# A change to a kernel

A Trainium2 kernel in raw Bass. Each change is traced through the code before it is run; then its result is given, and at the end why.

## The inputs

From the reference program:

~~~python
D_MODEL = 1024
BATCH = 1
SEQ = 512
DEPTH = 2
HEAD_DIM = 64
H_A = D_MODEL // HEAD_DIM
KV_A = 4
G_A = H_A // KV_A
WINDOW_A = 128
BLOCK_A = 128
H_B = D_MODEL // HEAD_DIM
DILATED_GROUPS = ((128, 1), (512, 4), (2048, 16))
N_GROUPS_B = len(DILATED_GROUPS)
BLOCK_B = 64
D_FF = -(-8 * D_MODEL // (3 * 256)) * 256
RMS_EPS = 1e-6
NEG = -1e30
CTX_LEN = 256
GRID_W = 64
F_GROUPS = 4
F_GROUP_DIM = D_MODEL // 16
F_WIDTH = F_GROUPS * F_GROUP_DIM
G_HEADS = 4
G_HEAD_DIM = D_MODEL // 16
G_WIDTH = G_HEADS * G_HEAD_DIM
CHUNK = 128
A_HEADS = 8
A_NOPE = D_MODEL // 16
A_ROPE = D_MODEL // 32
A_V = D_MODEL // 16
A_QK = A_NOPE + A_ROPE
A_WIDTH = A_HEADS * A_V
Q_LORA = D_MODEL // 4
KV_LORA = D_MODEL // 8
MIX_WIDTH = F_WIDTH + G_WIDTH + A_WIDTH
IN_WIDTH = 2 * F_WIDTH + 3 * G_WIDTH + Q_LORA + KV_LORA + A_ROPE + A_WIDTH
ROPE_BASE = 10000.0
EPS = 1e-6
Q_BLOCK = 128
_drawn_inputs = setup_inputs
def setup_inputs(seed=0):
    out = dict(first_inputs(seed))
    for name, value in second_inputs(seed + 1).items():
        if name != "x":
            out[name + "_2"] = value
    return out
def setup_inputs(seed=0):
    import zlib
    import numpy as np
    out = dict(_drawn_inputs(seed))
    spreads = {}
    factors = {'norm_mix': 4.547,
     'sink_a': 4.811,
     'norm_final': 2.728,
     'ctx_2': 8.0,
     'c_ctx_2': 3.093,
     'b_mod_2': 5.935,
     'norm_g_2': 7.586,
     'g_ln_g_2': 8.0,
     'g_bs_2': 8.0,
     'q_a_g_2': 8.0,
     'w_uq_2': 3.103,
     'kv_a_g_2': 8.0,
     'q_norm_g_2': 8.0,
     'k_norm_g_2': 8.0}
    for name, (base, spread) in spreads.items():
        noise = np.random.default_rng([zlib.crc32(name.encode()), seed]).standard_normal(out[name].shape)
        drawn = base * np.exp(spread * noise) if base else spread * noise
        out[name] = __import__('jax').numpy.asarray(drawn.astype(out[name].dtype))
    for name, factor in factors.items():
        out[name] = (out[name] * factor).astype(out[name].dtype)
    return out
~~~

## The kernel

This version passes the check below. Parts that the changes do not touch are left out, as marked.

~~~python
import numpy as np
from concourse import bass, mybir
from concourse.alu_op_type import AluOpType as ALU
F32 = mybir.dt.float32
F32R = mybir.dt.float32r
ACT = mybir.ActivationFunctionType
AX = mybir.AxisListType
P = 128
D_MODEL = 1024
KT = D_MODEL // P
SEQ = 512
TT = SEQ // P
CTX = 256
# ... lines 14 to 16 left out
HD = 64
D_FF = 2816
FT = D_FF // P
WIN = 128
DIL = 4
MT = 3 * KT
A_HEADS, A_NOPE, A_ROPE, A_V = 8, 64, 32, 64
A_QK = A_NOPE + A_ROPE
BIG = 1e32
RING = 4
LEAD = 3
MROWS = 5
def stream_plan():
# ... lines 30 to 38 stand in the diff
    s += [("down", 0, j) for j in range(FT)]
    for p in range(8):
        for g in range(3):
            s += [("bq", g, p), ("bk", g, p), ("bv", g, p), ("mod", *mod.pop(0))]
    s += [("ob", t) for t in range(KT)]
# ... lines 44 to 56 left out
def natural(ap):
# ... lines 58 to 62 left out
class Core:
    def __init__(self, nc, io, V_):
        self.nc, self.io, self.V_ = nc, io, V_
        self.T, self.V, self.A, self.G, self.S = nc.tensor, nc.vector, nc.scalar, nc.gpsimd, nc.sync
        sb = self.sb
        self.ps = nc.alloc_psum_tensor("ps", [P, 8, 512], F32)
        off = (nc.sbuf_base + 31) // 32 * 32
        self.w_lo = nc.alloc_sbuf_tensor("w_lo", [P, RING, 1024], F32R)
# ... lines 71 to 74 left out
        self.ident = sb("ident", [P, P])
# ... lines 76 to 79 left out
        self.modraw = [sb(f"modraw{l}", [P, MT * 4]) for l in range(2)]
        self.modv = sb("modv", [P, 2, MT, 2])
        self.amul = sb("amul", [P, 2, KT, 2])
        self.r_tok = sb("r_tok", [P, 3, NT])
        self.RB1 = sb("RB1", [P, SEQ])
        self.RB = sb("RB", [P, ALLT])
# ... lines 86 to 89 left out
        self.w_low = nc.alloc_semaphore("w_low")
        self.w_used = nc.alloc_semaphore("w_used")
        self.d_const = nc.alloc_semaphore("d_const")
        self.d_x = [nc.alloc_semaphore(f"d_x{i}") for i in range(4)]
        self.d_y = nc.alloc_semaphore("d_y")
        self.d_out = nc.alloc_semaphore("d_out")
        self.ones_set = nc.alloc_semaphore("ones_set")
        self.c_high = nc.alloc_semaphore("c_high")
        self.c_low = nc.alloc_semaphore("c_low")
# ... lines 99 to 102 left out
        self.inverted = Count(nc, "inverted")
# ... lines 104 to 109 left out
    def ctx(self, name, shape, dt=F32):
        size = int(np.prod(shape[1:])) * 4
        t = self.nc.alloc_sbuf_tensor_at(name, shape, dt, offset=self.offset)
        self.offset += (size + 31) // 32 * 32
        return t
    def vcol(self, name, i=0):
        return self.vec[:, self.V_[name] + i * KT:self.V_[name] + (i + 1) * KT]
    def flat(self, bank, start, n):
        return self.ps[:, :, :].rearrange("p b n -> p (b n)")[:, bank * 512 + start:bank * 512 + start + n]
    def split_high(self, n):
        if n < NB:
# ... lines 121 to 135 stand in the diff
    def feat_chunk(self, n, out, h, ks):
        wh, wl = self.weights(n, KT)
        for k in ks:
            ins = self.mm3(out, wh[:, k, :], wl[:, k, :], h[0][:, k, :], h[1][:, k, :], k == 0, k == KT - 1)
        return ins
    def mod_chunk(self, n, out, ks):
        wh, wl = self.weights(n, KT)
        for k in ks:
            self.T.matmul(out[:, 0:4], wh[:, k, :], self.c4[:, k, :], start=k == 0, stop=False)
            ins = self.T.matmul(out[:, 0:2], wl[:, k, :], self.c4[:, k, 0:2], start=False, stop=k == KT - 1)
        return ins
    def sum_rows(self, bank, src, start, stop):
        return self.T.matmul(self.flat(bank, 0, src.shape[-1]), self.ones[:, :], src, start=start, stop=stop)
class Count:
    def __init__(self, nc, name):
        self.h = nc.alloc_semaphore(name)
# ... lines 152 to 156 left out
def sync_stream(c):
    S, w = c.S, c.io["wstream"]
    for n in range(NB):
        if n >= RING:
            S.wait_ge(c.w_used, n + 1 - RING)
# ... lines 162 to 168 left out
class Begin:
# ... lines 170 to 184 left out
    def tensor(self):
        c = self.c
        T = c.T
        T.wait_ge(c.ones_set, 1)
        T.wait_ge(c.d_const, 48)
        for k in range(2 * KT):
            T.wait_ge(c.squared.h, self.sq0 + k + 1)
            src = c.sq[:, k % 2, 0:SEQ] if k < KT else c.sq[:, k % 2, 0:CTX]
            c.sum_rows(0 if k < KT else 2, src, k % KT == 0, k % KT == KT - 1).then_inc(c.summed.h, 1)
        T.wait_ge(c.c_low, 1)
        T.wait_ge(c.h_low.h, self.hl0 + KT)
        T.wait_ge(c.rooted.h, self.st0 + 2)
    def vector(self):
        c, h = self.c, self.h
        V, gain = c.V, c.vcol("norm_mix", 0)
# ... lines 200 to 215 left out
        A, gain, cv = c.A, c.vcol("norm_mix", 0), c.V_["c"]
# ... lines 217 to 241 left out
        self.c, self.n0, self.nb, self.act, self.order = c, n0, nb, act, order
        self.h, self.gain, self.norder = h, gain, norder
        self.banks, self.late_at = banks, late_at
# ... lines 245 to 254 left out
        c, (ah, al) = self.c, self.act
        T = c.T
# ... lines 257 to 298 left out
        V = c.V
# ... lines 300 to 331 left out
        A = c.A
# ... lines 333 to 360 left out
        V, RB1, r12 = c.V, c.RB1[:, :], c.RB[:, 0:SEQ]
# ... lines 362 to 370 left out
        A, r12 = c.A, c.RB[:, 0:SEQ]
# ... lines 372 to 376 left out
        V, RB1 = c.V, c.RB1[:, :]
# ... lines 378 to 383 left out
class Units:
# ... lines 385 to 387 left out
        sem = lambda what: c.nc.alloc_semaphore(name + what)
        self.scored, self.turned, self.summed_v, self.out_turned = sem("scored"), sem("turned"), sem("summed_v"), sem("out_turned")
        self.biased, self.out_normed, self.out_low = sem("biased"), sem("out_normed"), sem("out_low")
        self.exped, self.copied, self.out_high = sem("exped"), sem("copied"), sem("out_high")
        self.sink_in, self.sink_exped = sem("sink_in"), sem("sink_exped")
        self.evacuated, self.mod_out, self.bias_made = sem("evacuated"), sem("mod_out"), sem("bias_made")
        self.v_made, self.v_turned, self.d_tables = sem("v_made"), sem("v_turned"), sem("d_tables")
        self.prob = [c.ctx(name + f"prob{i}", [P, width]) for i in range(2)]
        self.probT = [c.ctx(name + f"probT{i}", [P, width]) for i in range(2)]
        self.nm = [c.ctx(name + f"nm{i}", [P, 8]) for i in range(2)]
        self.den = [c.ctx(name + f"den{i}", [P, 8]) for i in range(2)]
        self.tmp8 = c.ctx(name + "tmp8", [P, 8])
        self.osb = c.ctx(name + "osb", [P, 512])
    def score(self, u, pieces):
        T = self.c.T
        if u >= self.nbuf:
            T.wait_ge(self.biased, u - self.nbuf + 1)
        for start, width, q, k in pieces:
            ins = T.matmul(self.c.flat(self.s_bank + u % self.nbuf, start, width), q, k, start=True, stop=True)
        ins.then_inc(self.scored, 1)
    def bias_and_max(self, u, n, bias):
        c = self.c
        c.V.wait_ge(self.scored, u + 1)
        if u >= 2:
            c.V.wait_ge(self.turned, u - 1)
        c.V.tensor_tensor_reduce(self.prob[u % 2][:, 0:n], c.flat(self.s_bank + u % self.nbuf, 0, n), bias,
                                 -(HD ** -0.5), 3e38, ALU.add, ALU.min,
                                 self.nm[u // 8 % 2][:, u % 8:u % 8 + 1]).then_inc(self.biased, 1)
    def exp(self, u, n):
        A, par, s = self.c.A, u // 8 % 2, u % 8
        A.wait_ge(self.biased, u + 1)
        A.activation(self.prob[u % 2][:, 0:n], self.prob[u % 2][:, 0:n], ACT.Exp, bias=self.nm[par][:, s:s + 1],
                     scale=-1.0, accum_out=self.den[par][:, s:s + 1]).then_inc(self.exped, 1)
    def turn_probs(self, u, n):
        c = self.c
        c.T.wait_ge(self.exped, u + 1)
        if u >= self.nbuf:
            c.T.wait_ge(self.copied, u - self.nbuf + 1)
        for k in range(n // P):
            ins = c.T.transpose(c.flat(self.t_bank + u % self.nbuf, k * P, P), self.prob[u % 2][:, k * P:(k + 1) * P],
                                c.ident[:, :])
        ins.then_inc(self.turned, 1)
    def copy_probs(self, u, n):
        c = self.c
        c.A.wait_ge(self.turned, u + 1)
        if u >= 2:
            c.A.wait_ge(self.summed_v, u - 1)
        c.A.activation(self.probT[u % 2][:, 0:n], c.flat(self.t_bank + u % self.nbuf, 0, n),
                       ACT.Copy).then_inc(self.copied, 1)
    def values(self, u, vs, col):
        c = self.c
        c.T.wait_ge(self.copied, u + 1)
        if u % 8 == 0 and u:
            c.T.wait_ge(self.out_normed, u // 8)
        for k, v in enumerate(vs):
            ins = c.T.matmul(c.flat(self.o_bank, col, HD), self.probT[u % 2][:, k * P:(k + 1) * P], v,
                             start=k == 0, stop=k == len(vs) - 1)
        ins.then_inc(self.summed_v, 1)
    def norm_out(self, tile, sink, spread):
        c, par = self.c, tile % 2
        V = c.V
# ... lines 449 to 459 left out
        V.tensor_tensor(self.osb[:, :].rearrange("p (u d) -> p u d", u=8),
                        c.flat(self.o_bank, 0, 512).rearrange("p (u d) -> p u d", u=8),
                        spread(self.den[par][:, :]), ALU.mult).then_inc(self.out_normed, 1)
    def exp_sinks(self, tile):
        c = self.c
        c.A.wait_ge(self.sink_in, tile + 1)
        c.A.activation(self.tmp8[:, :], self.tmp8[:, :], ACT.Exp).then_inc(self.sink_exped, 1)
    def turn_out(self, tile):
        c = self.c
        c.T.wait_ge(self.out_normed, tile + 1)
        if tile:
            c.T.wait_ge(self.out_low, tile)
        for b in range(4):
            ins = c.T.transpose(c.flat(self.ot_bank, b * P, P), self.osb[:, b * P:(b + 1) * P], c.ident[:, :])
        ins.then_inc(self.out_turned, 1)
    def write_high(self, tile, dst):
        c = self.c
        c.A.wait_ge(self.out_turned, tile + 1)
        c.A.activation(dst[:, tile * 512:(tile + 1) * 512], c.flat(self.ot_bank, 0, 512),
                       ACT.Copy).then_inc(self.out_high, 1)
    def write_low(self, tile, dst, hi):
        c = self.c
        c.V.wait_ge(self.out_high, tile + 1)
        cols = slice(tile * 512, (tile + 1) * 512)
        c.V.tensor_tensor(dst[:, cols], c.flat(self.ot_bank, 0, 512), hi[:, cols].bitcast(F32),
                          ALU.subtract).then_inc(self.out_low, 1)
    def turn_values(self, vT, bank, count):
        c = self.c
        c.T.wait_ge(self.v_made, count)
        for t in range(TT):
# ... lines 490 to 639 stand in the diff
        self.c, self.n0, self.h, self.ah, self.al, self.x_done = c, n0, h, ah, al, x_done
        self.dist = c.ctx("dist1", [P, DIL * self.NK])
        self.bias = [c.ctx(f"bias1_{i}", [P, self.NK]) for i in range(2)]
        self.qT = [[c.ctx(f"dqT{i}{g}", [P, SEQ]) for g in range(3)] for i in range(2)]
        self.kT = [[c.ctx(f"dkT{i}{g}", [P, SEQ]) for g in range(3)] for i in range(2)]
        self.vS = [[c.ctx(f"dvS{i}{g}", [P, DIL, P]) for g in range(3)] for i in range(2)]
        self.at = Units(c, "da_", 1, self.NK, 64)
        self.vT = c.ctx("dvT", [P, SEQ])
        self.pb = (6, 7)
    def project(self, j, s):
        c, at, n = self.c, self.at, self.n0 + 12 * j + s
        T, bank = c.T, self.pb[s % 2]
        T.wait_ge(c.w_low, n + 1)
        i = 12 * j + s - 2
        if i >= 0 and i % 4 == 3:
            T.wait_ge(at.mod_out, i // 4 + 1)
        elif i >= 0:
            T.wait_ge(at.evacuated, i // 4 * 3 + i % 4 + 1)
        if s % 4 == 3:
            c.mod_chunk(n, c.ps[:, bank, :], range(KT)).then_inc(c.w_used, 1)
            at.turn_values(self.vT, self.pb[(s - 1) % 2], j * 3 + s // 4 + 1)
        else:
            c.feat_chunk(n, c.ps[:, bank, :], self.h, range(KT)).then_inc(c.w_used, 1)
    def attend(self, tile, s):
        at, par, base = self.at, tile % 2, tile * 8
        q, k, v = self.qT[par], self.kT[par], self.vS[par]
        if s == 0:
            self.c.T.wait_ge(at.evacuated, tile * 9 + 9)
        if s < 8:
            e, r = s // 4, s % 4
            rows, own = slice(HD * e, HD * e + HD), slice(r * P, (r + 1) * P)
# ... lines 671 to 675 left out
        if 2 <= s <= 9:
            e, r = (s - 2) // 4, (s - 2) % 4
            cols = slice(HD * e, HD * e + HD)
# ... lines 679 to 682 left out
    def tensor(self):
        for j in range(9):
            for s in range(12):
                if j < 8:
                    self.project(j, s)
                if j:
                    self.attend(j - 1, s)
    def vector(self):
        c, at = self.c, self.at
        V = c.V
        for j in range(9):
            tile, par = j - 1, j % 2
            for s in range(12):
                g, what = s // 4, s % 4
# ... lines 697 to 700 left out
                elif j < 8:
                    V.wait_ge(c.w_used, self.n0 + j * 12 + s + 1)
                    src = c.ps[:, self.pb[s % 2], :]
                    if what == 2:
                        V.tensor_tensor(self.vT[:, :], src, c.RB[:, 0:SEQ], ALU.mult).then_inc(at.v_made, 1)
                    else:
                        dst = (self.qT, self.kT)[what][par][g]
# ... lines 708 to 716 left out
    def make_bias(self, tile, s):
        c, at, u = self.c, self.at, tile * 8 + s
        if u >= 2:
            c.A.wait_ge(at.biased, u - 1)
        c.A.activation(self.bias[s % 2][:, :], self.dist[:, s % 4 * self.NK:(s % 4 + 1) * self.NK], ACT.Copy,
                       scale=c.slope[:, 16 + tile * 2 + s // 4:17 + tile * 2 + s // 4]).then_inc(at.bias_made, 1)
    def scalar(self):
        c, at = self.c, self.at
        A = c.A
# ... lines 726 to 756 left out
        self.c, self.n0, self.h, self.mod = c, n0, h, mod
# ... lines 758 to 761 left out
        sem = lambda what: c.nc.alloc_semaphore(name + what)
# ... lines 763 to 775 left out
        T = c.T
# ... lines 777 to 804 left out
        V, rb = c.V, c.RB[:, 0:SEQ]
# ... lines 806 to 821 left out
        A = c.A
# ... lines 823 to 847 left out
    def last(self):
        self.c.T.wait_ge(self.m_low, FT)
def vector_modulation(c, rows_out):
    V, vec, V_ = c.V, c.vec, c.V_
# ... lines 852 to 869 left out
ROWS = (("cq", 0), ("cq", 1), ("ckv", 0), ("gg", 0), ("gg", 1), ("gu", 0), ("gu", 1), ("fg", 0), ("fg", 1),
        ("ag", 0), ("ag", 1), ("ag", 2), ("ag", 3))
class Layer:
    def __init__(self, c, l, n0, sems, final):
        self.c, self.l, self.n0, self.final, self.e = c, l, n0, final, sems
# ... lines 875 to 880 left out
        L = f"l{l}_"
# ... lines 882 to 901 left out
        after = c.offset
# ... lines 903 to 913 left out
        at = lambda name, shape, off, dt=F32: nc.alloc_sbuf_tensor_at(L + name, shape, dt, offset=off)
# ... lines 915 to 923 left out
        self.kT = c.ctx(L + "kT", [A_QK, A_HEADS, ALLT])
        self.qT = c.ctx(L + "qT", [A_QK, A_HEADS, ALLT])
        self.vS = c.ctx(L + "vS", [P, NT, A_HEADS * A_V])
        stage2 = c.offset
        sem = lambda what: nc.alloc_semaphore(L + what)
# ... lines 929 to 972 left out
        A = c.A
        for sem, some in ((self.d_s2, self.loads2), (self.d_s1, self.loads)):
# ... lines 975 to 984 left out
        V = c.V
# ... lines 986 to 1004 left out
        for lo, n, cond, _ in self.parts:
# ... lines 1006 to 1010 left out
        c, e, n0 = self.c, self.e, self.n0
        T, ps = c.T, c.ps
# ... lines 1013 to 1025 left out
        for lo, nn in ((0, SEQ), (SEQ, CTX)):
# ... lines 1027 to 1031 left out
        for i, (what, kk) in enumerate(ROWS):
# ... lines 1033 to 1063 left out
        T, bank, tiles = c.T, 0 if i < 2 else 1, self.width(ROWS[i][0]) // P
# ... lines 1065 to 1072 left out
        c, e, n0 = self.c, self.e, self.n0
        A = c.A
# ... lines 1075 to 1082 left out
        for i, (what, kk) in enumerate(ROWS):
# ... lines 1084 to 1114 left out
        c, e, n0, nt = self.c, self.e, self.n0, self.nt
        V, st, ng = c.V, self.st, self.nt * 4
# ... lines 1117 to 1138 left out
        for kk in range(2):
# ... lines 1140 to 1145 left out
        V, st, ng, gains, gcol = c.V, self.st, self.nt * 4, self.gains, self.gcol
# ... lines 1147 to 1171 left out
        T, ps, tm = c.T, c.ps, self.tm
# ... lines 1173 to 1215 left out
        V = c.V
# ... lines 1217 to 1239 left out
        A = c.A
# ... lines 1241 to 1260 left out
        T, ps = c.T, c.ps
# ... lines 1262 to 1290 left out
        A, ps = c.A, c.ps
# ... lines 1292 to 1333 left out
        V = c.V
# ... lines 1335 to 1345 left out
        V, (what, t) = c.V, self.jobs[i]
# ... lines 1347 to 1370 left out
        T, n = c.T, self.n0 + 18
# ... lines 1372 to 1389 left out
        V = c.V
# ... lines 1391 to 1410 left out
        A = c.A
# ... lines 1412 to 1423 left out
    def tensor(self):
        self.tensor_in()
        self.tensor_mix()
        self.tensor_heads()
        self.c.T.wait_ge(self.e.copied_out.h, self.co0 + self.nj)
        for j in self.joints:
            j.tensor()
        self.tensor_out()
# ... lines 1432 to 1461 left out
        self.projected, self.evacuated, self.job_squared = count("projected"), count("heads_evacuated"), count("job_squared")
        self.job_summed, self.job_rooted, self.finished = count("job_summed"), count("job_rooted"), count("finished")
        self.heads_turned, self.copied_out = count("heads_turned"), count("copied_out")
        self.queries, self.exped, self.out_high = count("j_queries"), count("j_exped"), count("j_out_high")
        self.maxed, self.copied, self.out_normed = count("j_maxed"), count("j_copied"), count("j_out_normed")
        self.gated, self.out_low = count("j_gated"), count("j_out_low")
        self.scored, self.turned = count("j_scored"), count("j_turned")
        self.summed_v, self.out_turned = count("j_summed_v"), count("j_out_turned")
class Joint:
    def __init__(self, layer, t0, nqb, nk, k0):
        self.y, self.c, self.e = layer, layer.c, layer.e
        self.t0, self.nqb, self.nk, self.k0 = t0, nqb, nk, k0
        c, e, spare = self.c, self.e, layer.spare
        L, units, top = f"j{layer.l}{t0}_", 8 * nqb, c.offset
        at = lambda name, off: c.nc.alloc_sbuf_tensor_at(L + name, [P, nk], F32, offset=off)
        self.qc = c.ctx(L + "qc", [A_QK, A_HEADS, P])
        self.prob = [at(f"prob{i}", spare + i * ALLT * 4) for i in range(2)]
        self.probT = [at("probT0", spare + 2 * ALLT * 4)[:, :], c.sq[:, 0, 0:nk]]
        self.nm = c.ctx(L + "nm", [P, A_HEADS])
        self.den = c.ctx(L + "den", [P, A_HEADS])
        self.rden = c.ctx(L + "rden", [P, A_HEADS])
        self.osb = c.ctx(L + "osb", [P, 512])
# ... lines 1484 to 1491 left out
    def turn_probs(self, u):
        c, e = self.c, self.e
        c.T.wait_ge(e.exped.h, self.ex0 + u + 1)
        if u:
            c.T.wait_ge(e.copied.h, self.cp0 + u)
        for k in range(self.nk // P):
            ins = c.T.transpose(c.flat(4, k * P, P), self.prob[u % 2][:, k * P:(k + 1) * P], c.ident[:, :])
        ins.then_inc(e.turned.h, 1)
    def sum_values(self, u):
        c, e, s, b = self.c, self.e, u % 8, u // 8
        c.T.wait_ge(e.copied.h, self.cp0 + u + 1)
        if s == 0 and b:
            c.T.wait_ge(e.out_normed.h, self.on0 + b)
        n = self.nk // P
        for k in range(n):
            ins = c.T.matmul(c.ps[:, 6, s * A_V:(s + 1) * A_V], self.probT[u % 2][:, k * P:(k + 1) * P],
                             self.y.vS[:, self.k0 // P + k, s * A_V:(s + 1) * A_V], start=k == 0, stop=k == n - 1)
        ins.then_inc(e.summed_v.h, 1)
    def tensor(self):
        c, e = self.c, self.e
        T = c.T
        cut = [(0, min(self.nk, 512))] + ([(512, self.nk - 512)] if self.nk > 512 else [])
# ... lines 1514 to 1536 left out
    def copy_probs(self, u):
        c, e = self.c, self.e
        c.V.wait_ge(e.turned.h, self.tr0 + u + 1)
        if u >= 2:
            c.V.wait_ge(e.summed_v.h, self.pv0 + u - 1)
        c.V.tensor_copy(self.probT[u % 2][:, 0:self.nk], c.flat(4, 0, self.nk)).then_inc(e.copied.h, 1)
    def vector(self):
        c, e, y = self.c, self.e, self.y
        V = c.V
        by_head = lambda ap: ap.rearrange("p (h d) -> p h d", h=A_HEADS)
        gt = c.sq[:, 1, 0:512].rearrange("p (f n) -> p f n", f=4)
        for u in range(self.units + 6):
# ... lines 1549 to 1568 left out
            if s == 5 and b:
                V.wait_ge(e.out_high.h, self.hi0 + b)
                V.tensor_tensor(y.m_lo[:, 4:8, self.cols(b - 1)], gt, y.m_hi[:, 4:8, self.cols(b - 1)].bitcast(F32),
                                ALU.subtract).then_inc(e.out_low.h, 1)
    def scalar(self):
        c, e, y = self.c, self.e, self.y
        A = c.A
        gt = c.sq[:, 1, 0:512].rearrange("p (f n) -> p f n", f=4)
        for u in range(self.units + 4):
            b, s = u // 8, u % 8
            if u < self.units:
                if s == 0:
                    if b:
                        A.wait_ge(e.scored.h, self.sc0 + u)
                    A.activation(self.qc[:, :, :], y.qT[:, :, self.cols(b)], ACT.Copy).then_inc(e.queries.h, 1)
                A.wait_ge(e.maxed.h, self.mx0 + u + 1)
                if u >= 2:
                    A.wait_ge(e.turned.h, self.tr0 + u - 1)
                A.activation(self.prob[u % 2][:, :], c.flat((0, 2)[u % 2], 0, self.nk), ACT.Exp, bias=self.nm[:, s:s + 1],
                             accum_out=self.den[:, s:s + 1]).then_inc(e.exped.h, 1)
            if s == 3 and b:
                A.wait_ge(e.gated.h, self.ga0 + b)
                A.activation(y.m_hi[:, 4:8, self.cols(b - 1)], gt, ACT.Copy).then_inc(e.out_high.h, 1)
        A.wait_ge(e.out_low.h, self.lo0 + self.nqb)
def build(nc, io, V_):
    c = Core(nc, io, V_)
    T, S = c.T, c.S
    h = (c.ctx("h_hi", [P, KT, SEQ], F32R), c.ctx("h_lo", [P, KT, SEQ], F32R))
    begin = Begin(c, h)
    body = c.offset
    ah, al = c.ctx("a_hi", [P, KT * SEQ], F32R), c.ctx("a_lo", [P, KT * SEQ], F32R)
# ... lines 1600 to 1606 stand in the diff
    n += 2 * FT
    f_banks = (0, 1, 6, 7, 2, 3, 4, 5)
    f0_out = OutProjection(c, n, FT, (f0.mh, f0.ml), natural, h, c.vcol("norm_mix", 1), residues, f_banks, 4)
    n += FT
# ... lines 1611 to 1627 left out
    assert n + 52 == NB
    begin.sync()
    sync_stream(c)
    S.wait_ge(c.x_added.h, c.x_added.n)
    S.dma_start(io["out"], c.x[:, :, :]).then_inc(c.d_out, 16)
    S.wait_ge(c.d_out, 16)
# ... lines 1634 to 1640 stand in the diff
    da_out.tensor(da.free_banks, da.written, lambda: None)
    f1.tensor()
    f1_out.tensor(f1.begin, f1.late, f1.last)
    l0.tensor()
    l1.tensor()
# ... lines 1646 to 1670 left out
def shape_constants():
# ... lines 1672 to 1674 left out
    dist0 = np.where(rel <= WIN, -rel, -BIG)
    t = 4 * j[:, None]
    keys = np.concatenate([DIL * np.arange(P) + r for r in range(DIL)])
    cols = []
# ... lines 1679 to 1700 left out
    half = A_ROPE // 2
# ... lines 1702 to 1712 left out
def lay_out(x):
    g = {n: np.asarray(v) for n, v in x.items()}
    colblk = lambda w, t: w[:, t * P:(t + 1) * P].reshape(KT, P, P).transpose(1, 0, 2).reshape(P, 1024)
# ... lines 1716 to 1718 left out
    wa = g["w_qkv_a"][0]
    waq, wak, wav = wa[:, :1024][:, qa], wa[:, 1024:1280], wa[:, 1280:1536]
# ... lines 1721 to 1723 left out
    o = dict(f=0, fg=256, gu=512, gv=768, gg=1024, cq=1280, ckv=1536, kr=1664, ag=1696)
    tokcols = np.concatenate([np.arange(256), np.arange(o["gv"], o["gv"] + 256)])
    feat = np.concatenate([np.arange(o[nme], o[nme] + w) for nme, w in
                           (("cq", 256), ("ckv", 128), ("gg", 256), ("gu", 256), ("fg", 256), ("ag", 512))])
    blocks = []
    for kind, *w in PLAN:
# ... lines 1730 to 1736 stand in the diff
            b = colblk(g["w_mod_2"][w[0]], w[1])
        elif kind == "modrow":
            first = (MT - 4 * MROWS + 4 * w[0]) * P
            b = g["w_mod_2"][1][w[1] * 2 * P:(w[1] + 1) * 2 * P, first:first + 4 * P]
            b = b.reshape(2, P, 4 * P).transpose(1, 0, 2).reshape(P, 1024)
        elif kind == "oa":
# ... lines 1743 to 1766 left out
    def add(name, a):
# ... lines 1768 to 1793 left out
def kernel(**inputs):
# ... lines 1795 to 1798 left out
    io = {n: nc.dram_tensor("in_" + n, a.shape, F32, kind="ExternalInput").ap() for n, a in arr.items()}
    io["out"] = nc.dram_tensor("out", (P, KT, SEQ), F32, kind="ExternalOutput").ap()
# ... lines 1801 to 1804 left out
~~~

## The check

Each version is built for the chip and then run in the instruction-level simulator with its race detector on. The run must end, and the outputs must be finite and agree with the reference within bounds. A version can fail by a data race, a semaphore race, a deadlock, NaN or inf, wrong values, a read of memory that it has not written, or a refusal by the build. The simulator fills memory that was never written with NaN and refuses most reads of bytes that still belong to an earlier tile.

## Change 1, to the kernel above

~~~diff
--- before.py
+++ after.py
@@ -30,9 +30,9 @@
     s = []
     mod = [(0, t) for t in range(MT)]
     mod1 = [(1, t) for t in range(MT)]
-    for m in range(2):
-        s += [("ak", m), ("av", m)] + [("aq", 4 * m + i) for i in range(4)]
-        s += [("mod", *mod1.pop(0)) for _ in range(2)]
+    s += [("ak", 0), ("av", 0), ("av", 1)] + [("aq", i) for i in range(4)]
+    s += [("ak", 1)] + [("aq", i) for i in range(4, 8)]
+    s += [("mod", *mod1.pop(0)) for _ in range(4)]
     s += [("oa", t) for t in range(KT)]
     for j in range(FT):
         s += [("gate", 0, j), ("up", 0, j)]
@@ -121,15 +121,15 @@
             self.A.wait_ge(self.landed[n % RING], 16 * (n // RING + 1))
             self.A.activation(self.w_hi[:, n % RING, :], self.w_raw[:, n % RING, :],
                               ACT.Copy).then_inc(self.w_high, 1)
-    def mm3(self, out, wh, wl, ah, al, start, stop, w_is_lhs=True):
-        T = self.T
+    def mm3(self, out, wh, wl, ah, al, start, stop, w_is_lhs=True, shared=False):
+        T, skip = self.T, dict(skip_group_check=True) if shared else {}
         if w_is_lhs:
             T.matmul(out, wh, ah, start=start, stop=False)
             T.matmul(out, wh, al, start=False, stop=False)
             return T.matmul(out, wl, ah, start=False, stop=stop)
-        T.matmul(out, ah, wh, start=start, stop=False)
-        T.matmul(out, ah, wl, start=False, stop=False)
-        return T.matmul(out, al, wh, start=False, stop=stop)
+        T.matmul(out, ah, wh, start=start, stop=False, **skip)
+        T.matmul(out, ah, wl, start=False, stop=False, **skip)
+        return T.matmul(out, al, wh, start=False, stop=stop, **skip)
     def weights(self, n, groups):
         return (self.w_hi[:, n % RING, :].rearrange("p (k m) -> p k m", k=groups),
                 self.w_lo[:, n % RING, :].rearrange("p (k m) -> p k m", k=groups))
@@ -490,150 +490,306 @@
             ins = c.T.transpose(c.ps[:, bank, t * P:(t + 1) * P], vT[:, t * P:(t + 1) * P], c.ident[:, :])
         ins.then_inc(self.v_turned, 1)
 class WindowAttention:
+    UNITS = 32
+    DONE = [min(64, (5 * (u + 1) + 1) // 2 if u < 16 else 40 + 2 * (u - 15)) for u in range(UNITS)]
     def __init__(self, c, n0, h, ah, al):
         self.c, self.n0, self.h, self.ah, self.al = c, n0, h, ah, al
         self.dist = c.ctx("dist0", [P, 3 * P])
         self.bias = [[c.ctx(f"bias0_{i}{e}", [P, 3 * P]) for e in range(2)] for i in range(2)]
-        self.kT = c.ctx("kT", [P, SEQ])
-        self.vS = c.ctx("vS", [P, TT, P])
+        self.kT = [c.ctx(f"kT{m}", [P, SEQ]) for m in range(2)]
         self.qT = [c.ctx(f"qT{i}", [P, SEQ]) for i in range(2)]
+        self.vS = c.ctx("vS", [P, TT, 256])
         self.sinks = c.ctx("sinks", [P, 64])
-        self.at = Units(c, "wa_", 2, 3 * P, 64)
-        self.vT = c.ctx("vT", [P, SEQ])
-        self.pb = (6, 7)
+        self.prob = [c.ctx(f"wprob{i}", [P, 2, 3 * P]) for i in range(2)]
+        self.probT = [c.ctx(f"wprobT{i}", [P, 2, 3 * P]) for i in range(2)]
+        self.nm = [c.ctx(f"wnm{i}", [P, 8]) for i in range(2)]
+        self.den = [c.ctx(f"wden{i}", [P, 8]) for i in range(2)]
+        self.tmp8 = c.ctx("wtmp8", [P, 8])
+        self.rden = c.ctx("wrden", [P, 8, HD])
+        self.RD = c.ctx("wRD", [P, SEQ])
+        self.osb = c.ctx("wosb", [P, SEQ])
+        sem = lambda what: c.nc.alloc_semaphore("wa_" + what)
+        self.r_turned, self.r_out, self.v_out = sem("r_turned"), sem("r_out"), sem("v_out")
+        self.evacuated, self.mod_out = sem("evacuated"), sem("mod_out")
+        self.bias_made, self.d_tables = sem("bias_made"), sem("d_tables")
+        self.scored, self.biased, self.exped = sem("scored"), sem("biased"), sem("exped")
+        self.turned, self.copied, self.summed_v = sem("turned"), sem("copied"), sem("summed_v")
+        self.sink_in, self.sink_exped, self.inverse = sem("sink_in"), sem("sink_exped"), sem("inverse")
+        self.spread, self.spread_out, self.out_normed = sem("spread"), sem("spread_out"), sem("out_normed")
+        self.out_high, self.out_low = sem("out_high"), sem("out_low")
+    CHUNKS = (("q", 1), ("q", 2), ("q", 3), ("k", 1), ("q", 4), ("q", 5), ("q", 6), ("q", 7))
     @staticmethod
-    def unit(s):
-        b, e = s // 2, s % 2
+    def keys(u):
+        b = u % 4
         lo, hi = max(b - 1, 0), min(b + 1, TT - 1)
-        return b, e, lo, hi - lo + 1
-    def chunk(self, m, cpos, ks):
-        c, at, n = self.c, self.at, self.n0 + 8 * m + cpos
-        T, bank = c.T, self.pb[cpos % 2]
-        if ks[0] == 0:
-            T.wait_ge(c.w_low, n + 1)
-            if cpos < 2 and m:
-                T.wait_ge(at.mod_out, m * 2 - 1 + cpos)
-            elif 2 <= cpos < 8:
-                T.wait_ge(at.evacuated, m * 6 + cpos - 1)
-        if cpos >= 6:
-            ins = c.mod_chunk(n, c.ps[:, bank, :], ks)
-        else:
-            ins = c.feat_chunk(n, c.ps[:, bank, :], self.h, ks)
-        if ks[-1] == KT - 1:
+        return b, lo, hi - lo + 1
+    def first_unit(self, tile):
+        if tile == 0:
+            return 2
+        return 3 + self.CHUNKS.index(("q", tile))
+    def spread_chunk(self, tile):
+        done = self.DONE[min(4 * tile + 4, self.UNITS - 1)]
+        return 9 if done == 64 else (done + 7) // 8
+    def tensor(self):
+        c = self.c
+        T, ps, n0 = c.T, c.ps, self.n0
+        T.wait_ge(c.w_low, n0 + 1)
+        c.feat_chunk(n0, ps[:, 6, :], self.h, range(KT)).then_inc(c.w_used, 1)
+        T.wait_ge(c.inverted.h, 1)
+        for t in range(TT):
+            ins = T.transpose(ps[:, 7, t * P:(t + 1) * P], c.RB[:, t * P:(t + 1) * P], c.ident[:, :])
+        ins.then_inc(self.r_turned, 1)
+        for half in range(2):
+            T.wait_ge(c.w_low, n0 + 2 + half)
+            wh, wl = c.weights(n0 + 1 + half, 4)
+            for t in range(TT):
+                ts = slice(t * P, (t + 1) * P)
+                for k in range(4):
+                    kk = 4 * half + k
+                    ins = c.mm3(c.flat(0, t * 256, 256), wh[:, k, :], wl[:, k, :], self.h[0][:, kk, ts],
+                                self.h[1][:, kk, ts], kk == 0 and t % 2 == 0, kk == KT - 1 and t % 2 == 1,
+                                w_is_lhs=False, shared=True)
             ins.then_inc(c.w_used, 1)
-    def scores(self, u, i):
-        b, e, lo, nk = self.unit(u % 8)
-        rows = slice(HD * e, HD * e + HD)
-        self.at.score(u, [(0, nk * P, self.qT[i % 2][rows, b * P:(b + 1) * P],
-                           self.kT[rows, lo * P:(lo + nk) * P])])
+        T.wait_ge(c.w_low, n0 + 4)
+        T.wait_ge(self.r_out, 1)
+        c.feat_chunk(n0 + 3, ps[:, 7, :], self.h, range(KT)).then_inc(c.w_used, 1)
+        done = 0
+        for u in range(self.UNITS + 2):
+            goal = self.DONE[u] if u < self.UNITS else 64
+            half = (done + goal) // 2
+            if u == 0:
+                self.slices(0, half)
+            if u < self.UNITS:
+                self.scores(u)
+            if u % 4 == 1 and u > 4:
+                self.spread_out_of(u // 4 - 1)
+            if u:
+                self.slices(done, half)
+            if 1 <= u <= self.UNITS:
+                self.turn_probs(u - 1)
+            self.slices(half, goal)
+            if 28 <= u < self.UNITS:
+                self.modulation(u - 28)
+            if u >= 2:
+                self.sum_values(u - 2)
+            done = goal
+    def slices(self, a, b):
+        c = self.c
+        for i in range(a, b):
+            x, k = i // 8, i % 8
+            n = self.n0 + 4 + x
+            if k == 0:
+                c.T.wait_ge(c.w_low, n + 1)
+                c.T.wait_ge(self.evacuated, x + 1)
+                for tile in range(8):
+                    if self.spread_chunk(tile) == x:
+                        c.T.wait_ge(self.spread_out, tile + 1)
+            ins = c.feat_chunk(n, c.ps[:, 6 + x % 2, :], self.h, [k])
+            if k == 7:
+                ins.then_inc(c.w_used, 1)
+    def modulation(self, i):
+        c, n = self.c, self.n0 + 12 + i
+        c.T.wait_ge(c.w_low, n + 1)
+        if i == 0:
+            c.T.wait_ge(self.evacuated, 9)
+            c.T.wait_ge(self.spread_out, 6)
+        c.mod_chunk(n, c.ps[:, 6, 4 * i:4 * i + 4], range(KT)).then_inc(c.w_used, 1)
+    def scores(self, u):
+        c, tile = self.c, u // 4
+        T = c.T
+        b, lo, nk = self.keys(u)
+        if b == 0:
+            if tile == 0:
+                T.wait_ge(self.v_out, 1)
+            T.wait_ge(self.evacuated, self.first_unit(tile))
+        if u:
+            T.wait_ge(self.biased, 2 * u)
+        for k in range(nk):
+            for e in range(2):
+                rows = slice(HD * e, HD * e + HD)
+                ins = T.matmul(c.ps[:, e, k * P:(k + 1) * P], self.qT[tile % 2][rows, b * P:(b + 1) * P],
+                               self.kT[tile // 4][rows, (lo + k) * P:(lo + k + 1) * P], start=True, stop=True)
+        ins.then_inc(self.scored, 1)
+    def turn_probs(self, u):
+        T, (b, lo, nk) = self.c.T, self.keys(u)
+        T.wait_ge(self.exped, 2 * u + 2)
+        if u:
+            T.wait_ge(self.copied, u)
+        for e in range(2):
+            for k in range(nk):
+                ins = T.transpose(self.c.ps[:, 2 + e, k * P:(k + 1) * P], self.prob[u % 2][:, e, k * P:(k + 1) * P],
+                                  self.c.ident[:, :])
+        ins.then_inc(self.turned, 1)
     def sum_values(self, u):
-        _, e, lo, nk = self.unit(u % 8)
-        self.at.values(u, [self.vS[:, lo + k, HD * e:HD * e + HD] for k in range(nk)], u % 8 * HD)
-    def tensor(self):
-        c, at = self.c, self.at
-        T = c.T
-        for m in range(2):
-            for cpos in range(3):
-                self.chunk(m, cpos, range(KT))
-            at.turn_values(self.vT, self.pb[1], m + 1)
-            for i in range(4):
-                tile = m * 4 + i
-                for s in range(8):
-                    if i < 3:
-                        self.chunk(m, 3 + i, [s])
-                    else:
-                        self.chunk(m, 6 + s // 4, [2 * (s % 4), 2 * (s % 4) + 1])
-                    u = tile * 8 + s
-                    if s == 0:
-                        T.wait_ge(at.evacuated, m * 6 + 3 + i)
-                    self.scores(u, i)
-                    if s >= 1:
-                        at.turn_probs(u - 1, self.unit(s - 1)[3] * P)
-                    if s >= 2:
-                        self.sum_values(u - 2)
-                    if s == 3 and i > 0:
-                        at.turn_out(tile - 1)
-                at.turn_probs(tile * 8 + 7, self.unit(7)[3] * P)
-                self.sum_values(tile * 8 + 6)
-                self.sum_values(tile * 8 + 7)
-            at.turn_out(m * 4 + 3)
-    def evacuate(self, m, cpos):
-        c, at = self.c, self.at
-        V, src = c.V, c.ps[:, self.pb[cpos % 2], :]
-        V.wait_ge(c.w_used, self.n0 + m * 8 + cpos + 1)
-        if cpos == 1:
-            V.tensor_tensor(self.vT[:, :], src, c.RB[:, 0:SEQ], ALU.mult).then_inc(at.v_made, 1)
-            V.wait_ge(at.v_turned, m + 1)
-            V.tensor_copy(self.vS[:, :, :].rearrange("p t n -> p (t n)"), src).then_inc(at.evacuated, 1)
-        else:
-            dst = self.kT if cpos == 0 else self.qT[cpos % 2]
-            V.tensor_tensor(dst[:, :], src, c.RB[:, 0:SEQ], ALU.mult).then_inc(at.evacuated, 1)
+        T, tile, (b, lo, nk) = self.c.T, u // 4, self.keys(u)
+        T.wait_ge(self.copied, u + 1)
+        if b == 0 and tile >= 2:
+            T.wait_ge(self.out_normed, tile - 1)
+        for k in range(nk):
+            for e in range(2):
+                rows, col = slice(HD * e, HD * e + HD), (2 * (tile // 4) + e) * HD
+                ins = T.matmul(self.c.ps[rows, 4 + tile % 2, b * P:(b + 1) * P], self.vS[:, lo + k, col:col + HD],
+                               self.probT[u % 2][:, e, k * P:(k + 1) * P], start=k == 0, stop=k == nk - 1)
+        ins.then_inc(self.summed_v, 1)
+    def spread_out_of(self, tile):
+        c, x = self.c, self.spread_chunk(tile)
+        c.T.wait_ge(self.inverse, tile + 1)
+        c.T.wait_ge(self.evacuated, min(x + 1, 10))
+        if tile == 7:
+            c.T.wait_ge(self.spread_out, 7)
+        for b in range(4):
+            ins = c.T.transpose(c.ps[:, 6 + x % 2, b * P:(b + 1) * P],
+                                self.rden[:, 2 * b:2 * b + 2, :].rearrange("p e d -> p (e d)"), c.ident[:, :])
+        ins.then_inc(self.spread, 1)
+    def evacuate(self, x):
+        c = self.c
+        what, i = (("k", 0), ("q", 0)) [x] if x < 2 else self.CHUNKS[x - 2]
+        bank = 6 + x % 2
+        c.V.wait_ge(c.w_used, self.n0 + (1, 4)[x] if x < 2 else self.n0 + 4 + x - 1)
+        dst = self.kT[i] if what == "k" else self.qT[i % 2]
+        c.V.tensor_tensor(dst[:, :], c.ps[:, bank, :], c.RB[:, 0:SEQ], ALU.mult).then_inc(self.evacuated, 1)
     def vector(self):
-        c, at = self.c, self.at
+        c = self.c
         V = c.V
-        V.wait_ge(at.d_tables, 32)
-        for m in range(2):
-            for cpos in range(3):
-                self.evacuate(m, cpos)
-            for i in range(4):
-                tile = m * 4 + i
-                V.wait_ge(at.bias_made, tile + 1)
-                for s in range(8):
-                    b, e, lo, nk = self.unit(s)
-                    off = P * (lo - b + 1)
-                    at.bias_and_max(tile * 8 + s, nk * P, self.bias[i % 2][e][:, off:off + nk * P])
-                    if s == 6 and i > 0:
-                        at.write_low(tile - 1, self.al, self.ah)
-                if i < 3:
-                    self.evacuate(m, 3 + i)
-                at.norm_out(tile, self.sinks[:, tile * 8:tile * 8 + 8],
-                            lambda r: r.unsqueeze(2).broadcast_to([P, 8, HD]))
-            at.write_low(m * 4 + 3, self.al, self.ah)
+        self.evacuate(0)
+        V.wait_ge(self.r_turned, 1)
+        V.tensor_copy(c.r_tok[:, 0, 0:TT], c.ps[:, 7, :].rearrange("p (t n) -> p t n", t=TT)[:, :, 0]).then_inc(self.r_out, 1)
+        V.wait_ge(self.d_tables, 32)
+        self.evacuate(1)
+        done = 0
+        for u in range(self.UNITS + 4):
+            goal = self.DONE[u] if u < self.UNITS else 64
+            if u < self.UNITS:
+                self.bias_and_max(u)
+            if u % 4 == 0 and u:
+                self.sink_sum(u // 4 - 1)
+            if 1 <= u <= self.UNITS:
+                self.copy_probs(u - 1)
+            if u % 4 == 0 and u:
+                self.invert(u // 4 - 1)
+            for x in range(done // 8, goal // 8):
+                self.evacuate(2 + x)
+            if u % 4 == 2 and u > 4:
+                self.norm_out(u // 4 - 1)
+            if u % 4 == 3 and u > 4:
+                self.low_out(u // 4 - 1)
+            done = goal
+    def bias_and_max(self, u):
+        c, tile, (b, lo, nk) = self.c, u // 4, self.keys(u)
+        V, off = c.V, P * (lo - b + 1)
+        if b == 0:
+            V.wait_ge(self.bias_made, tile + 1)
+        V.wait_ge(self.scored, u + 1)
+        if u >= 2:
+            V.wait_ge(self.turned, u - 1)
+        for e in range(2):
+            V.tensor_tensor_reduce(self.prob[u % 2][:, e, 0:nk * P], c.ps[:, e, 0:nk * P],
+                                   self.bias[tile % 2][e][:, off:off + nk * P], -(HD ** -0.5), 3e38, ALU.add, ALU.min,
+                                   self.nm[tile % 2][:, 2 * b + e:2 * b + e + 1]).then_inc(self.biased, 1)
+    def copy_probs(self, u):
+        c, nk = self.c, self.keys(u)[2]
+        c.V.wait_ge(self.turned, u + 1)
+        if u >= 2:
+            c.V.wait_ge(self.summed_v, u - 1)
+        c.V.tensor_copy(self.probT[u % 2][:, :, 0:nk * P], c.ps[:, 2:4, 0:nk * P]).then_inc(self.copied, 1)
+    def sink_sum(self, tile):
+        c, par = self.c, tile % 2
+        c.V.wait_ge(self.exped, 8 * tile + 8)
+        c.V.tensor_tensor(self.tmp8[:, :], self.nm[par][:, :], self.sinks[:, tile * 8:tile * 8 + 8],
+                          ALU.add).then_inc(self.sink_in, 1)
+    def invert(self, tile):
+        V, den = self.c.V, self.den[tile % 2][:, :]
+        V.wait_ge(self.sink_exped, tile + 1)
+        V.tensor_tensor(den, den, self.tmp8[:, :], ALU.add)
+        V.drain()
+        V.reciprocal(den, den)
+        V.drain()
+        if tile:
+            V.wait_ge(self.spread, tile)
+        V.tensor_copy(self.rden[:, :, :], den.unsqueeze(2).broadcast_to([P, 8, HD])).then_inc(self.inverse, 1)
+    def norm_out(self, tile):
+        V = self.c.V
+        V.wait_ge(self.summed_v, 4 * tile + 4)
+        V.wait_ge(self.spread_out, tile + 1)
+        if tile:
+            V.wait_ge(self.out_high, tile)
+        V.tensor_tensor(self.osb[:, :], self.c.ps[:, 4 + tile % 2, :], self.RD[:, :], ALU.mult).then_inc(self.out_normed, 1)
+    def low_out(self, tile):
+        V, cols = self.c.V, slice(tile * SEQ, (tile + 1) * SEQ)
+        V.wait_ge(self.out_high, tile + 1)
+        V.tensor_tensor(self.al[:, cols], self.osb[:, :], self.ah[:, cols].bitcast(F32), ALU.subtract).then_inc(self.out_low, 1)
     def make_bias(self, tile):
-        c, at = self.c, self.at
+        c = self.c
         if tile >= 2:
-            c.A.wait_ge(at.biased, tile * 8 - 8)
+            c.A.wait_ge(self.biased, 8 * tile - 8)
         for e in range(2):
             ins = c.A.activation(self.bias[tile % 2][e][:, :], self.dist[:, :], ACT.Copy,
                                  scale=c.slope[:, tile * 2 + e:tile * 2 + e + 1])
-        ins.then_inc(at.bias_made, 1)
+        ins.then_inc(self.bias_made, 1)
+    def exp(self, u):
+        A, par, (b, lo, nk) = self.c.A, u // 4 % 2, self.keys(u)
+        for e in range(2):
+            s, p = 2 * b + e, self.prob[u % 2][:, e, 0:nk * P]
+            A.wait_ge(self.biased, 2 * u + e + 1)
+            if b == 0 and e == 0 and u >= 8:
+                A.wait_ge(self.inverse, u // 4 - 1)
+            A.activation(p, p, ACT.Exp, bias=self.nm[par][:, s:s + 1], scale=-1.0,
+                         accum_out=self.den[par][:, s:s + 1]).then_inc(self.exped, 1)
     def scalar(self):
-        c, at = self.c, self.at
+        c, n0 = self.c, self.n0
         A = c.A
-        A.dma_start(self.dist[:, :], c.io["dist0"]).then_inc(at.d_tables, 16)
-        A.dma_start(self.sinks[:, :], c.io["sinks"]).then_inc(at.d_tables, 16)
-        A.wait_ge(at.d_tables, 32)
-        for m in range(2):
-            n = self.n0 + 8 * m + LEAD
-            for cpos in range(3):
-                c.split_high(n + cpos)
-            self.make_bias(m * 4)
-            for i in range(4):
-                tile = m * 4 + i
-                if i < 3:
-                    c.split_high(n + 3 + i)
-                    self.make_bias(tile + 1)
-                for s in range(8):
-                    at.exp(tile * 8 + s, self.unit(s)[3] * P)
-                    if s >= 1:
-                        at.copy_probs(tile * 8 + s - 1, self.unit(s - 1)[3] * P)
-                    if s == 5 and i > 0:
-                        at.write_high(tile - 1, self.ah)
-                    if i == 3 and s in (3, 7):
-                        c.split_high(n + 6 + s // 4)
-                at.copy_probs(tile * 8 + 7, self.unit(7)[3] * P)
-                at.exp_sinks(tile)
-            for q in range(2):
-                A.wait_ge(c.w_used, self.n0 + m * 8 + 6 + q + 1)
-                A.activation(c.modraw[1][:, (m * 2 + q) * 4:(m * 2 + q) * 4 + 4], c.ps[:, self.pb[q], 0:4],
-                             ACT.Copy).then_inc(at.mod_out, 1)
-            at.write_high(m * 4 + 3, self.ah)
+        A.dma_start(self.dist[:, :], c.io["dist0"]).then_inc(self.d_tables, 16)
+        A.dma_start(self.sinks[:, :], c.io["sinks"]).then_inc(self.d_tables, 16)
+        c.split_high(n0 + 3)
+        A.wait_ge(self.d_tables, 32)
+        self.make_bias(0)
+        c.split_high(n0 + 4)
+        A.wait_ge(self.r_out, 1)
+        A.wait_ge(c.w_used, n0 + 3)
+        for t in range(TT):
+            ins = A.activation(self.vS[:, t, :], c.flat(0, t * 256, 256), ACT.Copy, scale=c.r_tok[:, 0, t:t + 1])
+        ins.then_inc(self.v_out, 1)
+        c.split_high(n0 + 5)
+        split = n0 + 6
+        for u in range(self.UNITS + 4):
+            if u < self.UNITS:
+                self.exp(u)
+            if u % 4 == 0 and u:
+                A.wait_ge(self.sink_in, u // 4)
+                A.activation(self.tmp8[:, :], self.tmp8[:, :], ACT.Exp).then_inc(self.sink_exped, 1)
+            if u % 4 == 1 and u > 4:
+                self.copy_spread(u // 4 - 1)
+            if u % 4 == 2 and u > 4:
+                tile = u // 4 - 1
+                A.wait_ge(self.out_normed, tile + 1)
+                A.activation(self.ah[:, tile * SEQ:(tile + 1) * SEQ], self.osb[:, :], ACT.Copy).then_inc(self.out_high, 1)
+            if u % 4 == 2 and u < 28:
+                self.make_bias(u // 4 + 1)
+            free = 4 + (self.DONE[u - 1] // 8 if 1 <= u <= self.UNITS else 0 if u == 0 else 8) + max(0, min(4, u - 28))
+            while split < n0 + 4 + free and split < n0 + 16 + LEAD:
+                c.split_high(split)
+                split += 1
+            if u == self.UNITS:
+                A.wait_ge(c.w_used, n0 + 16)
+                A.activation(c.modraw[1][:, 0:16], c.ps[:, 6, 0:16], ACT.Copy).then_inc(self.mod_out, 1)
+        assert split == n0 + 16 + LEAD
+    def copy_spread(self, tile):
+        c = self.c
+        c.A.wait_ge(self.spread, tile + 1)
+        if tile:
+            c.A.wait_ge(self.out_normed, tile)
+        c.A.activation(self.RD[:, :], c.ps[:, 6 + self.spread_chunk(tile) % 2, :], ACT.Copy).then_inc(self.spread_out, 1)
     def free_banks(self):
-        self.c.T.wait_ge(self.at.evacuated, 12)
-        self.c.T.wait_ge(self.at.mod_out, 4)
-        self.c.T.wait_ge(self.at.out_low, 7)
+        self.c.T.wait_ge(self.biased, 64)
+        self.c.T.wait_ge(self.copied, 32)
+        self.c.T.wait_ge(self.evacuated, 10)
+        self.c.T.wait_ge(self.out_low, 6)
     def written(self):
-        self.c.T.wait_ge(self.at.out_low, 8)
+        self.c.T.wait_ge(self.spread_out, 8)
+        self.c.T.wait_ge(self.out_normed, 8)
+        self.c.T.wait_ge(self.out_low, 7)
+    def last(self):
+        self.c.T.wait_ge(self.out_low, 8)
 class DilatedAttention:
     NK = SEQ + 2 * P
     def __init__(self, c, n0, h, ah, al, x_done):
@@ -1600,7 +1756,7 @@
     wa = WindowAttention(c, 0, h, ah, al)
     n = 16
     banks = (2, 3, 4, 5, 6, 7, 0, 1)
-    wa_out = OutProjection(c, n, KT, (ah, al), natural, h, c.vcol("norm_ffn", 0), natural, banks, 6)
+    wa_out = OutProjection(c, n, KT, (ah, al), natural, h, c.vcol("norm_ffn", 0), natural, range(KT), 4)
     n += KT
     c.offset = body
     f0 = SwiGlu(c, n, "f0", h, False)
@@ -1634,7 +1790,7 @@
     gpsimd_stream(c)
     begin.tensor()
     wa.tensor()
-    wa_out.tensor(wa.free_banks, wa.written, lambda: None)
+    wa_out.tensor(wa.free_banks, wa.written, wa.last)
     f0.tensor()
     f0_out.tensor(f0.begin, f0.late, f0.last)
     da.tensor()
@@ -1730,7 +1886,7 @@
         if kind == "ak":
             b = colblk(wak, w[0])
         elif kind == "av":
-            b = colblk(wav, w[0])
+            b = wav[w[0] * 512:(w[0] + 1) * 512].reshape(4, P, 256).transpose(1, 0, 2).reshape(P, 1024)
         elif kind == "aq":
             b = colblk(waq, w[0])
         elif kind == "mod":
~~~

### Trace

1. The hunks, in order.
- `stream_plan`: the order of the first 16 weight blocks becomes ak0, av0, av1, aq0-3, ak1, aq4-7, four mods.
- `mm3`: a `shared` flag passes `skip_group_check` to the data-stationary form.
- `WindowAttention`: new buffers (kT×2, vS of 256 columns, paired prob/probT, rden, RD, osb), 21 semaphores, banks 0-1 scores, 2-3 transposes, 4-5 values, 6-7 projections, spreads and mods.
- `build`: wa_out gets banks `range(KT)`, late_at 4, and `wa.last`.
- `lay_out`: an "av" block is 512 input rows by 256 columns.

2. Plan against indices. n0=0: block 0 ak0, 1-2 av, 3 aq0, 4-11 q1,q2,q3,k1,q4..q7, 12-15 mods. `CHUNKS` lists the same eight, and `n = self.n0 + 4 + x` fits. Mods pop 0..3 into columns 0..15 of `modraw[1]`, as before. The "av" reshape (4,P,256) matches `c.weights(n0 + 1 + half, 4)` with kk=4*half+k. This closes.

3. V projection. The output `c.flat(0, t * 256, 256)` puts t=0,1 in bank 0 and t=2,3 in bank 1. Does the second column group lose bits? Start is true only at kk==0 and even t, so each bank is cleared once. The odd t finds its bits clear and overwrites, which is the Trainium skill's first idiom on the PSUM page (disjoint columns, `first_mm` only on the first matmul there). Bank 0 held Begin's sums; `T.wait_ge(c.rooted.h, self.st0 + 2)` precedes. Who writes `r_tok`? V copies column 0 of four transposes of RB in bank 7 and raises r_out; A waits r_out and w_used 3 before scaling. T refills bank 7 only after r_out. The wait `c.inverted ≥ 1` should cover RB, but its producer line is left out.

4. `DONE`: u=0..15 gives 3,5,8,10,13,15,18,20,23,25,28,30,33,35,38,40; then 42,44 up to 64 at u=27. Chunks x=0..7 end at u=2,6,9,12,15,19,23,27. Scores of tile 1 (u=4) wait evacuated 3; tile 4 (u=16) waits 7, which includes k1; tile 7 (u=28) waits 10, raised by V at u=27. `qT[i % 2]` reuse: q2 is written in V's u=6, after V saw scored 7, so tile 0's reads (units 0-3) ended. q7 comes at u=27, after tile 5's units 20-23. This closes.

5. Banks 6 and 7 are shared by slices and spreads. `spread_chunk` for tiles 0..7: 2,3,5,6,7,8,9,9.
- Tile 0 at u=5: bank 6, waits evacuated 3 (x=0 out); x=1 is then in bank 7. x=2 starts at u=6 and waits spread_out 1.
- Tile 1 at u=9: bank 7, evacuated 4; x=3 starts at slice 24 in the same u, after the spread is issued, and waits spread_out 2.
- Tile 3 at u=17: bank 6, evacuated 7, while x=5 fills bank 7.
- Tile 5 at u=25: bank 6; modulation at u=28 waits evacuated 9 and spread_out 6.
- Tiles 6 and 7: bank 7; tile 7 waits spread_out 7.
No chunk is overwritten half done.

6. Could T's wait on spread_out 2 at u=9 lock? It needs A's `copy_spread(1)`, after exp(9), which needs scores(9), already issued, and out_normed 1 from V's u=6. `spread_out_of(1)` needs inverse 2, from V's u=8 after sink_exped 2, from A's u=8. No edge points back to later T work. At the tail T runs u to 33, V and A to 35; tile 7 is spread at 33, normed at 34, low at 35.

7. The unit pipeline. Scores(u) waits biased 2u, so banks 0-1 were fully read. `turn_probs(u)` waits exped 2u+2 and copied u, freeing banks 2-3. V's write of `prob[u % 2]` waits turned u-1, meaning unit u-2 is transposed. `copy_probs(v)` waits summed_v v-1, meaning unit v-2. First trip: scores(0) waits v_out 1 and evacuated 2. Middle trip u=16: biased 32, from V's unit 15. Last, unit 31: turned in T's u=32, copied in V's u=32, summed at T's 33. This closes.

8. Row and column tiles. In `scores`, e selects SBUF rows 64e, a row tile, and bank e, so two row tiles never share a bank. In `sum_values` the outputs `ps[rows, 4 + tile % 2, ...]` share a bank on different quadrants as column tiles. Does the e=1 start clear e=0's open group? The Trainium skill limits the zero region on the PSUM page to the quadrants written, so e=0 on partitions 0-63 and e=1 on 64-127 are independent. Starting b=1 clears finished columns' bits only. The group check on these is not shown; it is a residual risk. Bank 4 is refilled for tile 2 after out_normed 1.

9. Statistics. nm[0] is rewritten at u=8; V waited exped 8 in `sink_sum(0)`, so A's bias reads ended. den[0] is rewritten by exp(8) after inverse 1. `sink_sum` reads nm after exped, which follows biased, so the same-engine read is ordered. `invert` has drains between dependent operations and waits sink_exped. rden is rewritten after `spread ≥ tile`. RD waits out_normed; osb waits out_high, and between `low_out` of the earlier tile and the next `norm_out` stand V's drains in `invert`. Layout: rden block b holds (e d), transposed to partitions e*64+d, matching the value rows and `sinks` order 2b+e. bias for tile t waits biased 8t-8, the end of tile t-2.

10. Weight ring. A splits 3, 4, 5, then up to block 7+DONE[u-1]//8, plus `max(0, min(4, u - 28))` for the mods. Block n needs n-3 uses; 4+DONE[u-1]//8 blocks were used by T's u-1. u=0: blocks 6,7 need 3 and 4 uses, all before unit 0. u=31: `free` is 15, so split reaches 18, needing mod block 14, T's u=30. The cap 19 meets the assertion. No cycle.

11. The output projection. T first waits biased 64, copied 32 (banks 0-3 free); `written` waits spread_out 8 and out_normed 8, which free banks 4-7. Bank 6's modraw read has no own wait now. Is it exposed? A performs it at u=32, before the `copy_spread(7)` that raises spread_out 8, and the Trainium skill states ScalarE's queue is strict FIFO; that orders it. Projection uses out_low 6, 7, 8 in begin, late, last. Its body is left out; four early banks and a hook before the last two blocks fit the arguments passed by f0_out. All waits are met by V and A without T, so no hang.

12. Space and names. The window part grows by about 12 KiB to near 39 KiB; `DilatedAttention`, also holding ah/al, has 36 KiB in qT, kT and vS alone plus 18 KiB of tables, so the peak is elsewhere. Class-level `DONE` iterates `range(UNITS)`, evaluated in class scope, legal. Removed names (`at`, `pb`) are not used in printed lines elsewhere for wa.

13. Weighing. No fault follows from the printed lines. The riskiest new access is the spread transposes in banks 6-7 between accumulating chunks, closed by `c.T.wait_ge(self.spread_out, tile + 1)` and the evacuated waits. What remains open is the hidden OutProjection body, RB's producer and the group check on column tiles. The forecast is a pass.

Verdict before the run: it passes the check (chance of passing: 82 in 100).

### Result

The version passed the check. It also gave the right result on a Trainium2 chip.

## Why change 1 passed

A near version deadlocked:

~~~text
DeadlockException: Deadlock detected!
simulate(): machine quiescent with 31 timeline(s) still parked — deadlock:
  core 0 I-14532: parked on SemWait { wait: SyncWait { sync_type: semaphore, id: 136, ant_name: Some("wa_turned"), wait_mode: sem_ge_imm, wait_value: Some(25), wait_reg: None }, receive_overhead_ns: 11 }
  core 0 I-17060: parked on SemWait { wait: SyncWait { sync_type: semaphore, id: 142, ant_name: Some("wa_spread"), wait_mode: sem_ge_imm, wait_value: Some(6), wait_reg: None }, receive_overhead_ns: 4 }
[cut]
~~~

From that version to this one:

~~~diff
--- before.py
+++ after.py
@@ -529,6 +529,6 @@
         return 3 + self.CHUNKS.index(("q", tile))
     def spread_chunk(self, tile):
-        x = (self.DONE[min(4 * tile + 4, self.UNITS - 1)] + 7) // 8
-        return 9 if x == 8 else x
+        done = self.DONE[min(4 * tile + 4, self.UNITS - 1)]
+        return 9 if done == 64 else (done + 7) // 8
     def tensor(self):
         c = self.c
@@ -593,4 +593,5 @@
         if i == 0:
             c.T.wait_ge(self.evacuated, 9)
+            c.T.wait_ge(self.spread_out, 6)
         c.mod_chunk(n, c.ps[:, 6, 4 * i:4 * i + 4], range(KT)).then_inc(c.w_used, 1)
     def scores(self, u):
~~~

The tightest place is where a spread borrows bank 6 or 7 between projection chunks. `spread_out_of` waits `evacuated ≥ min(x + 1, 10)`, so it may only name chunks that T has already issued. For tile 5, at u=25, `DONE[24]` is 58 and `(58 + 7) // 8` is 8. The line `return 9 if done == 64 else (done + 7) // 8` keeps 8: bank 6, `evacuated` 9, whose last chunk (x=6) ended at u=23, while x=7 accumulates in bank 7.

The near version turned that 8 into 9, since `9 if x == 8` could not tell 58 from 64. T then waited at u=25 for `evacuated` 10, the evacuation of x=7, whose slices T itself issues only up to u=27. The message fits: the wait on `wa_spread` 6 matches A in `copy_spread(5)`, and `wa_turned` 25 matches V in `copy_probs(24)`, because `turn_probs(24)` follows the spread on T. T's own wait is not in the printed part of the message, but these two place it: V is past `bias_and_max(25)`, so T has issued `scores(25)`, and V raised `inverse` 6 at u=24, so in `spread_out_of(5)` only the wait on `evacuated` 10 can hold T.

Moving tile 5 to bank 6 also puts it in front of the mod chunks. The added `c.T.wait_ge(self.spread_out, 6)` makes them wait until the spread is copied out; its absence with the new mapping was not run. The deciding rule, that an in-order T cannot wait for its own later work, comes from the code.

The trace in hindsight. The forecast was right. Step 5 decided it, with the right mapping "2,3,5,6,7,8,9,9", but for tile 5 it never wrote down the wait on `evacuated` 9. Step 6 tested a lock only at u=9, so u=25, where the near version stopped, was not examined.

Step 12 is false in "near 39 KiB": the printed window buffers sum to 38,816 bytes, 37.9 KiB; the growth of 12 KiB is right. The other recounted numbers hold.

Steps 3, 11 and 13 left RB's producer and the OutProjection body to omitted lines, and step 8 left the group check open. The pass settles these for this version: the run raised no error on the groups and showed no race there.

To carry over. When a schedule lends a PSUM bank between chunks that the same in-order engine issues, compute for every loan the count it waits for and check that the work behind that count was issued earlier. Test any end-of-schedule special case against middle indices that round to the same value.
